# Modulated block: two-direction mLSTM, window pooling and squared-ReLU MLP

A Trainium2 kernel in Tile, and a series of changes to it. Each change is traced through the code, then its result is given.

The kernel keeps activations as transposed blocks of 128 channels by 384 tokens and multiplies them on the tensor engine as float32r high and low parts, with three products per weight tile accumulated in PSUM. Modulation vectors in `mod` come from `ada_w`, either by matmuls, as in `ada_mat` and `ada_eight`, or by vector-engine sums in `ada_vec`; these generators are stepped between the main products. Tiles come from tagged pools: eight PSUM banks of tag `ps`, 55 SBUF slots of tag `t`, and small rotating buffers for weights. The scheduling layer derives the waits from the tile accesses, while `manual_schedule` fixes program order on the engines it names.

## The kernel

This version passes the check below. Parts that the changes do not touch are left out, as marked.

~~~python
from contextlib import ExitStack
import concourse.bass as bass
import concourse.tile as tile
from concourse import mybir
from concourse._compat import with_exitstack
F32 = mybir.dt.float32
F32R = mybir.dt.float32r
AF = mybir.ActivationFunctionType
ALU = mybir.AluOpType
AX = mybir.AxisListType
P = 128
D = 2048
KT = D // P
NTOK = 384
NH = 8
M = 1024
DFF = 8192
EPS = 1e-6
WINDOWS = (2, 4, 8, 16)
GROUPS = ((0, 128), (128, 384))
C_ID, C_ONE, C_SEL, C_U, C_NU, C_L, C_NL, C_PC, C_PL = 0, 1, 2, 3, 4, 5, 6, 7, 11
N_CST = 15
N_SLOT = 55
N_W = 4
N_ADA = 4
N_E = 1
XT_AT = 0
ADA_STEPS = (4, 0, 4, 0, 0)
X_ORDER = "tatatatattaatabata"
N_X = 4
RATE_GF = 0.4
RATE_GS = 0.25
S_FIRST, S_LAST, N_LAST = 1, 6, 2
LAG = 4
RATES = (1.5, 1.3, 1.3)
GATE_AT = 1, 6, 10
@with_exitstack
def hymba_kernel(
    ctx: ExitStack,
    tc: tile.TileContext,
    x_prompt, x_sample, c, state_C, state_n, state_m, c_ctx, w_in, gate_bias, mlstm_norm_w,
    pool_w, pool_scale, w_out, ada_w, ada_b, norm_w, w1, w2, consts,
    y_prompt, y_sample, new_C, new_n, new_m,
):
    nc = tc.nc
    w_in, w_out, w1, w2, ada_w = w_in[0], w_out[0], w1[0], w2[0], ada_w[0]
    const = ctx.enter_context(tc.tile_pool(name="const", bufs=1))
    wp = ctx.enter_context(tc.tile_pool(name="wp", bufs=3))
    slots = ctx.enter_context(tc.tile_pool(name="slots", bufs=N_SLOT))
    ada_scope = ExitStack()
    adap = ada_scope.enter_context(tc.tile_pool(name="adap", bufs=1, side="right"))
    psum = ctx.enter_context(tc.tile_pool(name="psum", bufs=8, space=bass.MemoryType.PSUM))
    dram = ctx.enter_context(tc.tile_pool(name="dram", bufs=1, space=bass.MemoryType.DRAM))
    def slot(name, dt=F32):
        return slots.tile([P, 386], dt, tag="t", name=name)
    def bank(name):
        return psum.tile([P, 512], F32, tag="ps", name=name)
    cst = const.tile([P, 3, P], F32, name="cst")
    cs_src = consts.rearrange("p (n q) -> p n q", q=P)
    ident = cst[:, C_ID, :]
    ones = cst[:, C_ONE, :]
    cc = const.tile([P, 2, 16], F32, name="cc")
    vp_scope, pre_scope = ExitStack(), ExitStack()
    vp = vp_scope.enter_context(tc.tile_pool(name="vp", bufs=1))
    pre = pre_scope.enter_context(tc.tile_pool(name="pre", bufs=1))
    prm = pre.tile([P, 2, P], F32, name="prm")
    masks = vp.tile([P, N_CST - 3, P], F32, name="masks")
    vsb = [vp.tile([P, NH, 129], F32, name=f"v{i}") for i in range(3)]
    gsb = vp.tile([P, 3, 32], F32, name="gsb")
    x_tok = [pre.tile([P, D], F32, tag=f"x{i}", name=f"xtok{i}") for i in range(3)]
    for t, src in zip(x_tok, (x_prompt[0], x_sample[0, 0:128], x_sample[0, 128:256])):
        nc.sync.dma_start(t, src)
    nc.scalar.dma_start(cst[:, 0:3], cs_src[:, 0:3])
    nc.scalar.dma_start(cc[:, 0, :], c_ctx.rearrange("(p j) -> p j", j=16))
    nc.scalar.dma_start(cc[:, 1, :], c[0].rearrange("(p j) -> p j", j=16))
    nc.gpsimd.dma_start(prm[0:96, 1, :], ada_b[0].rearrange("(r p) -> r p", p=P))
    nc.gpsimd.dma_start(prm[0:64, 0, :], norm_w[0].rearrange("i (k p) -> (i k) p", p=P))
    nc.gpsimd.dma_start(prm[64:72, 0, :], mlstm_norm_w[0].rearrange("(k p) -> k p", p=P))
    nc.gpsimd.dma_start(prm[72:80, 0, :], pool_scale[0].rearrange("(k p) -> k p", p=P))
    gbias = const.tile([P, 32], F32, name="gbias")
    nc.gpsimd.dma_start(gbias, gate_bias[0].rearrange("g h -> (g h)").partition_broadcast(P))
    mprev = const.tile([40, 3], F32, name="mprev")
    nc.vector.memset(mprev, 0.0)
    for d in range(2):
        nc.gpsimd.dma_start(mprev[32 * d:32 * d + 8, 1 + d:2 + d], state_m[0, 0, d, :].unsqueeze(1))
    mhalf = const.tile([P, 8], F32, name="mhalf")
    nc.vector.memset(mhalf, -0.5)
    order = ExitStack()
    order.enter_context(tc.manual_schedule(engines={mybir.EngineType.PE, mybir.EngineType.DVE, mybir.EngineType.Activation}))
    cT = adap.tile([P, 16, 38], F32, name="cT")
    nc.vector.memset(cT, 0.0)
    sg = const.tile([P, 2, 16], F32, name="sg")
    nc.scalar.activation(sg, cc, AF.Exp, scale=-1.0)
    nc.vector.tensor_scalar(sg, sg, 1.0, None, op0=ALU.add)
    nc.vector.reciprocal(sg, sg)
    nc.vector.tensor_tensor(sg, cc, sg, op=ALU.mult)
    nc.vector.tensor_copy(cT[:, :, 6:8], sg.rearrange("p g j -> p j g"))
    prmT = const.tile([P, 176], F32, name="prmT")
# ... lines 99 to 102 left out
    def load_w(pieces, name, n=1024, after=(), later=None):
        raw = wp.tile([P, 1024], F32, tag="raw", name=f"raw_{name}", bufs=3)
        a = pieces[0][1].shape[1]
        rv = raw[:, 0:n].rearrange("p (a b) -> p a b", a=a)
        for off, src in pieces:
            load_w.ins = nc.sync.dma_start(rv[:, :, off:off + src.shape[2]], src).ins
        hi = wp.tile([P, 1024], F32R, tag="hi", name=f"hi_{name}", bufs=N_W)
        lo = wp.tile([P, 1024], F32R, tag="lo", name=f"lo_{name}", bufs=N_W)
        with ExitStack() as es:
            for ins in after:
                es.enter_context(tc.issue_after(ins))
            nc.scalar.activation(hi[:, 0:n], raw[:, 0:n], AF.Copy)
            low = lambda: nc.vector.tensor_tensor(lo[:, 0:n], raw[:, 0:n], hi[:, 0:n].bitcast(F32), op=ALU.subtract)
            if later is None:
                low()
            else:
                later.append(low)
        return (hi[:, 0:n].rearrange("p (a b) -> p a b", a=a), lo[:, 0:n].rearrange("p (a b) -> p a b", a=a))
    def mm3(ps, lh, ll, rh, rl, start, stop):
        nc.tensor.matmul(ps, lh, rh, start=start, stop=False)
        nc.tensor.matmul(ps, lh, rl, start=False, stop=False)
        mm3.ins = nc.tensor.matmul(ps, ll, rh, start=False, stop=stop).ins
    def wview(w):
        return w.rearrange("(k p) n -> p k n", p=P)
    class Feed:
        def __init__(self, gen, rate):
            self.gen, self.rate, self.due = gen, rate, 0.0
        def __call__(self):
            self.due += self.rate
            while self.due >= 1.0:
                self.due -= 1.0
                next(self.gen, None)
        def finish(self):
            for _ in self.gen:
                pass
    steps_done = []
    def gemm_T(w, cols, xs, n, evac, feeds=(), korder=(0, 1, 2, 3), name="g", hold=None):
        wv = wview(w)
        acc = {}
        for g, c0 in enumerate(cols):
            for o in range(2):
                acc[g, o] = bank(f"acc_{name}_{c0}_{o}")
# ... lines 145 to 159 left out
    def split_T(src, name, n=NTOK):
        hi, lo = slot(f"{name}h", F32R), slot(f"{name}l", F32R)
        nc.scalar.activation(hi[:, 0:n], src, AF.Copy)
        nc.vector.tensor_tensor(lo[:, 0:n], src, hi[:, 0:n].bitcast(F32), op=ALU.subtract)
        return hi, lo
    def rstd_cols(out, ss, n, scale):
        nc.vector.tensor_scalar(out, ss, scale, EPS, op0=ALU.mult, op1=ALU.add)
        nc.gpsimd.tensor_tensor(out, out, mhalf[:, 0:n], op=ALU.pow)
    def bcast_row(col, name, ps=None):
        dg = slot(f"dg_{name}")
        dgv = dg[:, 0:NTOK].rearrange("p (i t) -> p i t", t=P)
        nc.vector.tensor_tensor(dgv, ident.unsqueeze(1).to_broadcast([P, 3, P]), col.unsqueeze(2).to_broadcast([P, 3, P]), op=ALU.mult)
        ps = bank(f"bc_{name}") if ps is None else ps
        nc.tensor.matmul(ps[:, 0:NTOK], ones, dg[:, 0:NTOK], start=True, stop=True)
        return ps
    mod = const.tile([P, 6, KT, 2], F32, name="mod")
    aw = ada_w.rearrange("(p j) n -> p j n", j=16)
    def ada_gate(parts, raws):
        n = len(parts)
        ps = bank("ada_gate")
        for b, (i, k0, _) in enumerate(parts):
            j0 = 0
            while j0 < 16:
# ... lines 183 to 190 left out
                for j, slab in run:
                    g = j % 4
                    nc.tensor.matmul(ps[32 * g:32 * g + 32], cT[:, j, 6 - 2 * b:38 - 2 * b], slab,
                                     start=b == 0 and j < 4, stop=b == n - 1 and j >= 12)
                if b < n - 1 or j0 < 16:
                    yield
        yield from ada_rows(parts, ps)
    def ada_mat(parts, tags=("ada",), raws=None):
        n, nk = len(parts), parts[0][2]
        w, nj = nk * P, 8 // nk
        ps = bank(f"ada_{parts[0][0]}_{parts[0][1]}")
        for b, (i, k0, _) in enumerate(parts):
            c0 = i * D + k0 * P
            for j0 in range(0, 16, nj):
                tag = tags[b % len(tags)]
                raw = raws.pop(0) if raws else None
                if raw is None:
                    raw = (wp if tag == "lo" else adap).tile([P, nj, w], F32, tag=tag, name=f"ada_raw_{i}_{k0}_{j0}", bufs=N_W if tag == "lo" else N_ADA)
                    nc.sync.dma_start(raw, aw[:, j0:j0 + nj, c0:c0 + w])
                for a in range(nj):
                    j = j0 + a
                    g = j % 4
                    nc.tensor.matmul(ps[32 * g:32 * g + 32, 0:w], cT[:, j, 6 - 2 * b:38 - 2 * b], raw[:, a, :],
                                     start=b == 0 and j < 4, stop=b == n - 1 and j >= 12)
                if b < n - 1 or j0 + nj < 16:
                    yield
        yield from ada_rows(parts, ps)
    def ada_rows(parts, ps):
        n, nk = len(parts), parts[0][2]
        w = nk * P
        sb = adap.tile([P, 512], F32, tag="adasb", name=f"ada_sb_{parts[0][0]}_{parts[0][1]}", bufs=1)
        with tc.high_priority():
            nc.scalar.activation(sb[:, 0:w], ps[:, 0:w], AF.Copy)
        yield
        at = 256 if w <= 256 else 0
        for k in range(nk):
            nc.tensor.matmul(ps[:, at + 8 * k:at + 8 * k + 2 * n], sb[:, k * P:(k + 1) * P], cst[:, C_SEL, 0:2 * n], start=True, stop=True)
        for b, (i, k0, _) in enumerate(parts):
            ada_finish(i, k0, nk, ps[:, at:at + 8 * nk].rearrange("p (k r) -> p k r", r=8)[:, :, 2 * b:2 * b + 2])
        yield
    def ada_finish(i, k0, nk, ps):
        v = mod[:, i, k0:k0 + nk, :]
        nc.vector.tensor_tensor(
            v, ps,
            abias[:, i, k0:k0 + nk].unsqueeze(2).to_broadcast([P, nk, 2]), op=ALU.add)
        if i in (1, 4):
            w = nw[:, i // 2, k0:k0 + nk].unsqueeze(2).to_broadcast([P, nk, 2])
            nc.vector.scalar_tensor_tensor(v, v, 1.0, w, op0=ALU.add, op1=ALU.mult)
        elif i in (2, 5):
            w = nw[:, 1 if i == 2 else 3, k0:k0 + nk].unsqueeze(2).to_broadcast([P, nk, 2])
            nc.vector.tensor_tensor(v, v, w, op=ALU.mult)
    vec = {}
    def ada_vec(i, c, n):
        acc = vec["acc"].tile([P, 2, n], F32, tag="adaacc", name=f"ada_acc_{i}_{c}", bufs=1)
        c0, nj = i * D + c, vec["slab"] // n
        def load(t):
            raw = vec["pool"].tile([P, nj, n], F32, tag="ada", name=f"ada_raw_{i}_{c}_{t}", bufs=vec["bufs"])
            nc.sync.dma_start(raw, aw[:, nj * t:nj * t + nj, c0:c0 + n])
            return raw
        beside = vec.get("beside", {})
        raw = load(0)
        yield
        for t in range(16 // nj):
            if t in beside:
                next(beside[t], None)
            ahead = load(t + 1) if t < 16 // nj - 1 else None
            for a in range(nj):
                for g in range(2):
                    cj = sg[:, g, nj * t + a:nj * t + a + 1]
                    if t == 0 and a == 0:
                        nc.vector.tensor_scalar(acc[:, g, :], raw[:, a, :], cj, None, op0=ALU.mult)
                    else:
                        nc.vector.scalar_tensor_tensor(acc[:, g, :], raw[:, a, :], cj, acc[:, g, :], op0=ALU.mult, op1=ALU.add)
            raw = ahead
            if ahead is not None:
                yield
        yield
        w = n // 2
        nk = w // P
        if "end" in beside:
            next(beside["end"], None)
        ps = bank(f"adav_{i}_{c}")
        for h in range(2):
            for g in range(2):
                r = 32 * (2 * h + g)
                nc.tensor.matmul(ps[r:r + 32, 0:w], ones[:, 0:32], acc[:, g, h * w:(h + 1) * w], start=True, stop=True)
        sb = vec["pool"].tile([P, 512], F32, tag="adasb", name=f"adav_sb_{i}_{c}", bufs=1)
        nc.scalar.activation(sb[:, 0:w], ps[:, 0:w], AF.Copy)
        yield
        pf = bank(f"adaf_{i}_{c}")
        for k in range(nk):
            nc.tensor.matmul(pf[:, 4 * k:4 + 4 * k], sb[:, k * P:(k + 1) * P], ident[:, 0:P:32], start=True, stop=True)
        for h in range(2):
            ada_finish(i, c // P + nk * h, nk, pf[:, 0:4 * nk].rearrange("p (k r) -> p k r", r=4)[:, :, 2 * h:2 * h + 2])
        yield
    ksteps = [(k, 2) for k in range(0, KT, 2)]
    NS = len(ksteps)
    def first_ada():
        for k0, nk in ksteps:
            if k0 == 0:
                yield from ada_mat([(1, k0, nk)])
                yield from ada_mat([(0, k0, nk)], ("lo",))
            elif k0 == 2:
                yield from ada_mat([(0, k0, nk), (1, k0, nk)])
            else:
                yield from ada_eight(k0)
    def ada_eight(k0):
        ps = bank(f"ada_{k0}")
        raws = []
        for m in (3, 3, 2):
            for _ in range(m):
                i, j0 = divmod(4 * len(raws), 16)
                raw = (spare.pop(0) if len(raws) < 4 else
                       adap.tile([P, 4, 256], F32, tag="ada", name=f"ada_raw_{i}_{k0}_{j0}", bufs=N_ADA))
                if len(raws) < 4:
                    spare.append(raw)
                nc.sync.dma_start(raw, aw[:, j0:j0 + 4, i * D + k0 * P:i * D + k0 * P + 256])
                raws.append(raw)
            if m == 3:
                yield
        for b, i in enumerate((0, 1)):
            for j in range(16):
                g = j % 4
                nc.tensor.matmul(ps[32 * g:32 * g + 32, 0:256], cT[:, j, 6 - 2 * b:38 - 2 * b], raws[4 * i + j // 4][:, j % 4, :],
                                 start=b == 0 and j < 4, stop=b == 1 and j >= 12)
        yield from ada_rows([(0, k0, 2), (1, k0, 2)], ps)
    ada0 = first_ada()
    pp = bank("pp")
    nc.tensor.transpose(pp[:, 0:96], prm[0:96, 1, :], ident[0:96, 0:96])
    nc.tensor.transpose(pp[:, 96:176], prm[0:80, 0, :], ident[0:80, 0:80])
    nc.vector.tensor_copy(prmT[:, 80:176], pp[:, 0:96])
    nc.vector.tensor_copy(prmT[:, 0:80], pp[:, 96:176])
    ssq = const.tile([P, 3, 2], F32, name="ssq")
    junk = wp.tile([P, 1024], F32, tag="hi", name="junk", bufs=N_W)
    rx = const.tile([P, 3], F32, name="rx")
# ... lines 326 to 328 left out
    xT_dram = dram.tile([P, KT, NTOK], F32, name="xT_dram")
    xT = []
    rbc = pre.tile([P, NTOK], F32, name="rbc")
    ss = const.tile([P, 3], F32, name="ss")
    nc.vector.tensor_reduce(ss, ssq, axis=AX.X, op=ALU.add)
    rstd_cols(rx, ss, 3, 1.0 / D)
    xt_late = []
    def transpose_x(k, later=False):
        ps = bank(f"xt_{k}")
        for i in range(3):
            nc.tensor.transpose(ps[:, i * P:(i + 1) * P], x_tok[i][:, k * P:(k + 1) * P], ident)
        t = slot(f"xT{k}")
        xT.append(t)
        def copy():
            if k % 2:
                nc.scalar.activation(t[:, 0:NTOK], ps[:, 0:NTOK], AF.Copy)
            else:
                nc.vector.tensor_copy(t[:, 0:NTOK], ps[:, 0:NTOK])
        if later:
            xt_late.append(copy)
        else:
            copy()
    for op in X_ORDER:
        if op == "t":
            transpose_x(len(xT))
        elif op == "a":
            next(ada0)
        else:
            nc.vector.tensor_copy(rbc, bcast_row(rx, "rx")[:, 0:NTOK])
    h = []
    wv_in = wview(w_in)
    U0, V0 = 4 * M + 32, 2 * M
    u_sb = [pre.tile([P, D], F32, tag=f"x{i}", name=f"u{i}") for i in range(3)]
    spare = [t.rearrange("p (j c) -> p j c", c=256) for t in (*(t[:, M:] for t in u_sb), masks[:, 0:8].rearrange("p n q -> p (n q)"))]
    for i in range(3):
        nc.gpsimd.memset(vsb[i][:, :, 128:129], 1.0)
    chunks = [("u", 0, 512), ("u", 512, 512), ("v", 0, 3), ("v", 3, 3), ("v", 6, 2)]
    def make_h(s, between=None):
        ts = []
        for k in range(ksteps[s][0], sum(ksteps[s])):
            t, hi, lo = slot(f"hm{k}"), slot(f"hh{k}", F32R), slot(f"hl{k}", F32R)
            ts.append((k, t, hi, lo))
            for g, (a, b) in enumerate(GROUPS):
                nc.vector.scalar_tensor_tensor(t[:, a:b], xT[k][:, a:b], mod[:, 1, k, g:g + 1], rbc[:, a:b], op0=ALU.mult, op1=ALU.mult)
        if between is not None:
            between()
        for k, t, hi, lo in ts:
            for g, (a, b) in enumerate(GROUPS):
                i1 = nc.scalar.activation(hi[:, a:b], t[:, a:b], AF.Identity, bias=mod[:, 0, k, g:g + 1])
                i2 = nc.vector.scalar_tensor_tensor(lo[:, a:b], t[:, a:b], mod[:, 0, k, g:g + 1], hi[:, a:b].bitcast(F32), op0=ALU.add, op1=ALU.subtract)
            h.append((hi, lo))
        return i1.ins, i2.ins
    def load_chunk(s, ci, after=(), later=None):
        kind, c0, w = chunks[ci]
        ks = slice(ksteps[s][0], sum(ksteps[s]))
        if kind == "u":
            n, pieces = w, [(0, wv_in[:, ks, U0 + c0:U0 + c0 + w])]
        else:
            n, pieces = w * P, [(0, wv_in[:, ks, V0 + c0 * P:V0 + (c0 + w) * P])]
            if c0 == 6:
                pieces.append((n, wv_in[:, ks, 4 * M:4 * M + 32]))
                n += 32
        return load_w(pieces, f"{kind}_{c0}_{s}", ksteps[s][1] * n, after, later) + (n,)
    lo_later = []
    w_first = load_chunk(0, 0, later=lo_later)
    def shift_rows():
        for _ in range(2):
            transpose_x(len(xT), True)
        next(ada0)
        for _ in range(2):
            transpose_x(len(xT), True)
    h_ins = make_h(0, shift_rows)
    lo_later[0]()
    for copy in xt_late:
        copy()
    order.close()
    order2 = ExitStack()
    order2.enter_context(tc.manual_schedule(engines={mybir.EngineType.PE}))
    for s in range(NS):
        for ci, (kind, c0, w) in enumerate(chunks):
            k0, nk = ksteps[s]
            hi, lo, n = w_first if s == 0 and ci < 2 else load_chunk(s, ci, h_ins if s == 0 else ())
            if s == NS - 1 and ci == 4:
                with tc.issue_after(load_w.ins):
                    nc.sync.dma_start(masks, cs_src[:, 3:N_CST])
            acc = [bank(f"{kind}_{c0}_{s}_{i}") for i in range(3)]
            ways = ((0, 0), (1, 0), (0, 1))
            for ps in [ways[n:n + 1] for n in range(3)] if s == ci == 0 else [ways]:
                for k in range(nk):
                    for i in range(3):
                        for a, b in ps:
                            nc.tensor.matmul(acc[i][:, 0:n], h[k0 + k][a][:, i * P:(i + 1) * P], (hi, lo)[b][:, k, :],
                                             start=k == 0 and a + b == 0, stop=k == nk - 1 and b == 1)
                    if ci == 3 and k == 0:
                        next(ada0, None)
            if s == ci == 0:
                w_first = load_chunk(0, 1, h_ins)
            if s == 0 and ci == XT_AT:
                while len(xT) < KT:
                    transpose_x(len(xT))
            for _ in range((ADA_STEPS if s == 0 else (1, 1, 1, 0, 0))[ci]):
                next(ada0, None)
            if ci == 3 and s < NS - 1:
                make_h(s + 1)
            for i in range(3):
                if kind == "u":
                    dst, src = u_sb[i][:, c0:c0 + w], acc[i][:, 0:n]
                else:
                    dst, src = vsb[i][:, c0:c0 + w, 0:128], acc[i][:, 0:w * P].rearrange("p (h e) -> p h e", e=P)
                if s == 0:
                    nc.scalar.activation(dst, src, AF.Copy)
                else:
                    nc.vector.tensor_tensor(dst, src, dst, op=ALU.add)
                if kind == "v" and c0 == 6:
                    nc.vector.tensor_tensor(gsb[:, i, :], acc[i][:, w * P:n], gbias if s == 0 else gsb[:, i, :], op=ALU.add)
    order2.close()
    hx = lambda k: h[k]
    mix = [None] * KT
    def pooling():
        for gi in range(4):
            ph = []
            for ct in range(2):
                ps = bank(f"pool_{gi}_{ct}")
                for i in range(3):
                    c0 = gi * 256 + ct * P
                    nc.tensor.matmul(ps[:, i * P:(i + 1) * P], u_sb[i][:, c0:c0 + P], masks[:, (C_PC if i == 0 else C_PL) + gi - 3, :], start=True, stop=True)
                ph.append(split_T(ps[:, 0:NTOK], f"p{gi}{ct}"))
            hi, lo = load_w([(0, pool_w[0, gi].rearrange("(k p) n -> p k n", p=P))], f"pw{gi}", n=512)
            yield
            for dt_ in range(2):
                ps = bank(f"poolo_{gi}_{dt_}")
                for ct in range(2):
                    s = slice(dt_ * P, (dt_ + 1) * P)
# ... lines 462 to 469 left out
    acol = vp.tile([P, 3, 2, 8], F32, name="acol")
    ecol = vp.tile([P, 3, 8, 2], F32, name="ecol")
    gcol = vp.tile([P, 3, 2, 8], F32, name="gcol")
    glast = vp.tile([P, 40], F32, name="glast")
    nT = vp.tile([P, 16], F32, name="nT")
    mrow = vp.tile([104, 3, P], F32R, name="mrow")
    pick = vp.tile([104, 40], F32R, name="pick")
    def gates():
        lf = vp.tile([P, 3, 2, 8], F32, name="lf")
        lt = vp.tile([P, 3, 2, 8], F32, name="lt")
        n_in = vp.tile([16, P], F32, name="n_in")
        nc.gpsimd.dma_start(n_in, state_n[0, 0].rearrange("d h e -> (d h) e"))
        gv = gsb.rearrange("p i (d q h) -> p i d q h", d=2, q=2)
        fg = gv[:, :, :, 1, :]
# ... lines 484 to 491 left out
        for t in (aS, bS, mS):
            nc.gpsimd.memset(t, 0.0)
        nc.vector.scalar_tensor_tensor(pick, ident[0:104, 0:40], -1.0, ident[0:104, 64:104], op0=ALU.mult, op1=ALU.subtract)
        yield
        ps_a, ps_b = bank("ps_a"), bank("ps_b")
        tri = ((C_U, C_NU), (C_L, C_NL))
        for i in range(3):
# ... lines 499 to 512 left out
        mnew = vp.tile([40, 1], F32, name="mnew")
# ... lines 514 to 532 left out
        gd = vp.tile([40, 40], F32, name="gd")
# ... lines 534 to 553 left out
    QS = 128.0 ** -0.5
    nout = vp.tile([P, 2, 8], F32, name="nout")
    ssh = vp.tile([P, 3, 8], F32, name="ssh")
    rsh = vp.tile([P, 3, 8], F32, name="rsh")
    def evac_q(t, ps):
        s = slot(f"q{t}")
        nc.scalar.activation(s[:, 0:NTOK], ps[:, 0:NTOK], AF.Copy, scale=QS)
        q_sb[t] = s
    def evac_k(t, ps):
        s = slot(f"k{t}")
        nc.scalar.activation(s[:, 0:NTOK], ps[:, 0:NTOK], AF.Copy)
        k_sb[t - 8] = s
    def attention(hp):
        h0 = 2 * hp
        C0, C1, hss = {}, {}, {}
        e = att.tile([P, 2, 2, 3, P], F32, tag="e", name=f"e_{hp}", bufs=N_E)
        for d in range(2):
            t = att.tile([P, 2, 129], F32, tag="C", name=f"C0_{hp}_{d}", bufs=5)
# ... lines 572 to 574 left out
        ws4 = att.tile([P, 4, 2], F32, tag="ws", name=f"ws_{hp}")
        steps = ((0, 0), (0, 1), (1, 0), (2, 1))
        def decays(d, hl):
            ps = bank(f"mb_{hp}_{d}_{hl}")
            c = 32 * d + h0 + hl
            nc.tensor.matmul(ps[:, 0:NTOK].rearrange("p (i t) -> p i t", t=P), pick[:, c:c + 1].to_broadcast([104, P]), mrow, start=True, stop=True)
            for i in range(3):
                nc.scalar.activation(e[:, d, hl, i, :], ps[:, i * P:(i + 1) * P], AF.Exp, bias=acol[:, i, d, h0 + hl:h0 + hl + 1])
# ... lines 583 to 592 left out
        def scores(i, sp):
            for hl in range(2):
                nc.tensor.matmul(sp[:, hl * P:(hl + 1) * P], k_sb[h0 + hl][:, i * P:(i + 1) * P], q_sb[h0 + hl][:, i * P:(i + 1) * P], start=True, stop=True)
        def keys(i, sp):
            for hl in range(2):
                nc.tensor.transpose(sp[:, hl * P:(hl + 1) * P], k_sb[h0 + hl][:, i * P:(i + 1) * P], ident)
        def weigh(i, sp):
            v = e[:, :, :, i, :]
            nc.vector.tensor_tensor(v, sp.rearrange("p (h t) -> p h t", t=P).unsqueeze(1).to_broadcast([P, 2, 2, P]), v, op=ALU.mult)
        def weighted(i, d, sp):
            ws = ws4[:, steps.index((i, d))]
            wk = att.tile([P, 2, P], F32, tag="wk", name=f"wk_{hp}_{i}_{d}", bufs=4)
            for hl in range(2):
                nc.scalar.activation(wk[:, hl, :], sp[:, hl * P:(hl + 1) * P], AF.Copy, scale=ws[:, hl:hl + 1])
            return wk
        def update(i, d, wk):
            out = att.tile([P, 2, 129], F32, tag="C", name=f"C1_{hp}_{i}_{d}", bufs=5)
# ... lines 610 to 619 left out
        def outputs(i):
            hs = att.tile([P, 2, P], F32, tag="hs", name=f"hs_{hp}_{i}", bufs=3)
            for hl in range(2):
# ... lines 623 to 627 left out
                if i > 0:
                    pi = bank(f"inter_{hp}_{i}_{hl}")
                    iv = pi[:, 0:260].rearrange("p (d e) -> p d e", e=130)[:, :, 0:129]
                    intra, num = num, att.tile([P, 2, 129], F32, tag="num", name=f"nsb_{hp}_{i}_{hl}", bufs=2)
# ... lines 632 to 637 left out
                unread = (num if i > 0 else att.tile([P, 2, 129], F32, tag="num", name=f"sq_{hp}_{hl}", bufs=2))[:, 1, 0:128]
                dn = att.tile([P, 2], F32, tag="dn", name=f"dn_{hp}_{i}_{hl}", bufs=4)
# ... lines 640 to 685 left out
    def mid_vec():
        for i, q in ((4, 0), (4, 1), (3, 0), (3, 1), (2, 0)):
            yield from ada_vec(i, 1024 * q, 1024)
    ada2 = Feed(mid_vec(), RATES[0])
    def qk(g, feeds):
        gemm_T(w_in, [g * 256], hx, NTOK, evac_q, feeds, name="q")
        gemm_T(w_in, [M + g * 256], hx, NTOK, evac_k, feeds, name="k")
    def store_xT():
        for k in range(KT):
            with tc.issue_after(load_w.ins):
                nc.sync.dma_start(xT_dram[:, k, :], xT[k][:, 0:NTOK])
            yield
# ... lines 698 to 706 left out
    accp = acc_scope.enter_context(tc.tile_pool(name="accp", bufs=1, side="right", reuse_waits="tile"))
    vec.update(pool=adap, acc=accp, slab=1024, bufs=N_ADA)
    att = att_scope.enter_context(tc.tile_pool(name="att", bufs=2, reuse_waits="tile"))
    gslab = att.tile([P, 1, 512], F32, name="gslab", bufs=1)
# ... lines 711 to 718 left out
    def evac_o(t, ps):
        hd = t - 24
        s = slot(f"sig{hd}")[:, 0:NTOK]
        nc.scalar.activation(s, ps[:, 0:NTOK], AF.Sigmoid)
        nc.vector.tensor_tensor(mix[hd][:, 0:NTOK], mix[hd][:, 0:NTOK], s, op=ALU.mult)
    def split_pool():
        for k in range(8, 16):
            mixs[k] = split_T(mix[k][:, 0:NTOK], f"mx{k}")
            mix[k] = None
            yield
# ... lines 729 to 735 left out
    n_o = vp.tile([16, P], F32, name="n_o")
# ... lines 737 to 742 left out
    mlp = ctx.enter_context(tc.tile_pool(name="mlp", bufs=2, reuse_waits="tile"))
    y = [mlp.tile([P, D], F32, name=f"y{i}", bufs=1) for i in range(3)]
    xb_scope = ExitStack()
    xbp = xb_scope.enter_context(tc.tile_pool(name="xbp", bufs=1, side="right", reuse_waits="tile"))
# ... lines 747 to 751 left out
    def accumulate_sq(src, acc, first, name):
        if first:
            nc.scalar.activation(acc[:, 0:NTOK], src, AF.Square)
        else:
            t = slot(f"sq_{name}")
            nc.scalar.activation(t[:, 0:NTOK], src, AF.Square)
            nc.vector.tensor_tensor(acc[:, 0:NTOK], acc[:, 0:NTOK], t[:, 0:NTOK], op=ALU.add)
    def evac_mo(t, ps):
        if t < KT - 2:
            accumulate_sq(ps[:, 0:NTOK], sqa, t == 0, f"mo{t}")
        else:
            sqs.append(slot(f"sq_mo{t}"))
            with tc.high_priority():
                nc.scalar.activation(sqs[-1][:, 0:NTOK], ps[:, 0:NTOK], AF.Square)
        mo[t] = ps
        for u in ((t,) if t < KT - 2 else () if t == KT - 2 else (KT - 2, KT - 1)):
            m = slot(f"mo{u}")
            nc.scalar.activation(m[:, 0:NTOK], mo[u][:, 0:NTOK], AF.Copy)
            mo[u] = m
# ... lines 771 to 780 left out
    for _ in mat:
        pass
    vec.pop("beside")
    def token_rstd_rows(accs, name, between=None):
        ps = bank(f"tr_{name}")
        na = len(accs)
        for n, acc in enumerate(accs):
            for i in range(3):
                token_rstd_rows.ins = nc.tensor.matmul(
                    ps[:, 496 + 3 * n + i:497 + 3 * n + i], acc[:, i * P:(i + 1) * P], ones[:, 0:1], start=True, stop=True).ins
        r = const.tile([P, 3], F32, name=f"r_{name}")
        if na == 1:
            rstd_cols(r, ps[:, 496:499], 3, 1.0 / D)
        else:
            nc.vector.tensor_reduce(r, ps[:, 496:496 + 3 * na].rearrange("p (n i) -> p i n", i=3), axis=AX.X, op=ALU.add)
            rstd_cols(r, r, 3, 1.0 / D)
        if between is not None:
            between()
        return bcast_row(r, name, ps)
    gf_dram = dram.tile([32, P], F32, name="gf_dram")
    def norm_h2():
        for k, (hi, lo) in enumerate(h2):
            t = mlp.tile([P, NTOK], F32, tag="z", name=f"h2n{k}", bufs=4)
            nc.vector.tensor_tensor(t, hi[:, 0:NTOK].bitcast(F32), lo[:, 0:NTOK].bitcast(F32), op=ALU.add)
            nc.vector.tensor_tensor(t, t, r2bc, op=ALU.mult)
            for g, (a, b) in enumerate(GROUPS):
                sh = mod[:, 3, k, g:g + 1]
                nc.scalar.activation(hi[:, a:b], t[:, a:b], AF.Identity, bias=sh)
                nc.vector.scalar_tensor_tensor(lo[:, a:b], t[:, a:b], sh, hi[:, a:b].bitcast(F32), op0=ALU.add, op1=ALU.subtract)
            yield
    z_even = []
    def evac_pair(t, ps):
        z = relu_first(t, ps) if t < 10 else mlp.tile([P, NTOK], F32, tag="z", name=f"z{t}", bufs=4)
# ... lines 814 to 816 left out
        if t % 2 == 0:
            z_even.append(z)
            return
        z0, s = z_even.pop(), mlp.tile([P, NTOK], F32, tag="z", name=f"s{t}", bufs=4)
        a11, a21, a12, a22 = z0[:, P:2 * P], z0[:, 2 * P:], z[:, P:2 * P], z[:, 2 * P:]
# ... lines 822 to 826 left out
        else:
            s3, d = mlp.tile([P, NTOK], F32, tag="z", name=f"d{t}", bufs=4), slot(f"hd{t}", F32R)
# ... lines 829 to 837 left out
    def gate_f():
        yield from ada_mat([(5, 0, 2), (5, 2, 2)], raws=early)
        for q in (1, 2, 3):
            yield from ada_vec(5, 512 * q, 512)
            if q == 1:
                vec["half"] = True
                while vec["half"]:
                    yield
        ps = bank("gfT")
        t = slot("gfT")[0:32, 0:P]
        nc.tensor.transpose(ps[0:32, 0:P], mod[:, 5].rearrange("p k g -> p (k g)"), ident)
        nc.vector.tensor_copy(t, ps[0:32, 0:P])
        nc.gpsimd.dma_start(gf_dram, t)
        yield
    xr = []
    for k in range(KT):
        xr.append(slot(f"xTr{k}"))
        nc.gpsimd.dma_start(xr[k][:, 0:NTOK], xT_dram[:, k, :])
    gfg = gate_f()
    def fill():
        with tc.issue_after(token_rstd_rows.ins):
            for _ in range(4):
                next(gfg)
    with tc.manual_schedule(engines={mybir.EngineType.PE}):
        r1bc = token_rstd_rows([sqa, sqs[0], sqs[1]], "r1", fill)
        fill()
    sqb = slot("sqb")
    h2 = []
    x1_dram = dram.tile([3, 4, 32, D], F32, name="x1_dram")
    x1_blk = x1_dram.rearrange("i q t c -> t (i q) c")
    def make_h2(k):
        if k < KT - N_X:
            hi, lo = slot(f"h2h{k}", F32R), slot(f"h2l{k}", F32R)
        else:
            hi, lo = (mlp.tile([P, 386], F32R, name=f"h2{c}{k}", bufs=1) for c in "hl")
        m = mo[k]
        for g, (a, b) in enumerate(GROUPS):
            nc.vector.scalar_tensor_tensor(m[:, a:b], m[:, a:b], mod[:, 2, k, g:g + 1], r1bc[:, a:b], op0=ALU.mult, op1=ALU.mult)
        nc.vector.tensor_tensor(m[:, 0:NTOK], xr[k][:, 0:NTOK], m[:, 0:NTOK], op=ALU.add)
        for g, (a, b) in enumerate(GROUPS):
            sc = mod[:, 4, k, g:g + 1]
            i1 = nc.scalar.activation(hi[:, a:b], m[:, a:b], AF.Copy, scale=sc)
# ... lines 880 to 882 left out
        nc.vector.tensor_tensor(lo[:, 384:386], mod[:, 3, k, :], hi[:, 384:386].bitcast(F32), op=ALU.subtract)
        h2.append((hi, lo))
    def hx2(k):
        while len(h2) <= k:
            make_h2(len(h2))
        return h2[k]
    def square_x1(k, eng):
        if k == 0:
            nc.scalar.activation(sqb[:, 0:NTOK], mo[k][:, 0:NTOK], AF.Square)
            return
        t = slot(f"sq_x1{k}")
        nc.scalar.activation(t[:, 0:NTOK], mo[k][:, 0:NTOK], AF.Square)
        eng.tensor_tensor(sqb[:, 0:NTOK], sqb[:, 0:NTOK], t[:, 0:NTOK], op=ALU.add)
    def store_x1():
        for k in range(KT):
            t = xbp.tile([P, NTOK], F32, tag="x1b", name=f"x1b{k}", bufs=2)
            nc.vector.transpose(t, mo[k][:, 0:NTOK])
            for b in range(4):
                c0 = k * P + 32 * b
                nc.gpsimd.dma_start(x1_blk[:, :, c0:c0 + 32], t[32 * b:32 * b + 32, :].rearrange("p (s c) -> p s c", c=32))
            mo[k] = None
            yield
    hid = {}
    r2bc = const.tile([P, NTOK], F32, name="r2bc")
    def relu_first(t, ps):
        z = mlp.tile([P, NTOK], F32, tag="z", name=f"z{t}", bufs=4)
        bz = mlp.tile([P, 2], F32, tag="bz", name=f"bz{t}")
        nc.vector.tensor_copy(bz, ps[:, 384:386])
        nc.vector.tensor_tensor(z, ps[:, 0:NTOK], r2bc, op=ALU.mult)
        for g, (a, b) in enumerate(GROUPS):
            nc.scalar.activation(z[:, a:b], z[:, a:b], AF.Relu, bias=bz[:, g:g + 1])
        return z
    def evac_hid(t, ps):
        z = relu_first(t, ps)
        nc.vector.tensor_tensor(z, z, z, op=ALU.mult)
        hid[t] = split_T(z, f"hid{t}")
    w2v = wview(w2)
    def mlp_mm(acc, k, t, xh, xl, hi, lo, ch):
        s = slice(t * P, (t + 1) * P)
        nc.tensor.matmul(acc, xh[:, s], hi, start=k == 8 * ch, stop=False)
        nc.tensor.matmul(acc, xh[:, s], lo, start=False, stop=False)
        nc.tensor.matmul(acc, xl[:, s], hi, start=False, stop=k == 8 * ch + 7)
# ... lines 925 to 966 left out
    def gate_late():
        while True:
            with tc.issue_after(late[0]):
                if next(gfg, "end") == "end":
                    return
            yield
# ... lines 973 to 978 left out
    def load_tail():
        for a, b in pieces:
            for g in range(2):
                gf[g, a] = slot(f"gf{g}_{a}")
                nc.gpsimd.dma_start(
                    gf[g, a][:, 0:b - a].rearrange("p (k c) -> p k c", c=P),
                    gf_dram.rearrange("(k g) c -> g k c", g=2)[g, a // P:b // P].partition_broadcast(P))
        for i in range(3):
            for a, b in pieces:
                x1t[i, a] = slot(f"x1t{i}_{a}")
                nc.gpsimd.dma_start(x1t[i, a][:, 0:b - a], x1_dram[i].rearrange("q t c -> (q t) c")[:, a:b])
    ssy = mlp.tile([P, 3, 5], F32, name="ssy", bufs=1)
    ry = mlp.tile([P, 3], F32, name="ry", bufs=1)
    def done(i, a, b, side=iter(())):
        jk = vec["pool"].tile([P, 512], F32, tag="adasb", name=f"jky{i}_{a}")
        n = a // 512 + (a % 512 > 0)
        nc.scalar.activation(jk[:, 0:b - a], y[i][:, a:b], AF.Square, accum_out=ssy[:, i, n:n + 1])
        next(side, None)
        for c, d in pieces:
            lo, hi = max(a, c), min(b, d)
            if lo < hi:
                nc.vector.tensor_tensor(y[i][:, lo:hi], y[i][:, lo:hi], gf[min(i, 1), c][:, lo - c:hi - c], op=ALU.mult)
    def norm_y(i, n):
        r = ry[:, i:i + 1]
        nc.vector.tensor_reduce(r, ssy[:, i, 0:n], axis=AX.X, op=ALU.add)
        rstd_cols(r, r, 1, 1.0 / D)
    def residual(i):
        dst = y_prompt[0] if i == 0 else y_sample[0, (i - 1) * P:i * P]
        for n, (a, b) in enumerate(pieces):
            nc.vector.scalar_tensor_tensor(y[i][:, a:b], y[i][:, a:b], ry[:, i:i + 1], x1t[i, a][:, 0:b - a], op0=ALU.mult, op1=ALU.add)
            (nc.sync if n % 2 else nc.scalar).dma_start(dst[:, a:b], y[i][:, a:b])
            yield
# ... lines 1011 to 1033 left out
    def mlp_seven(ch, n, strp, r16, r7, feeds=()):
        k0, c0, first = 8 * ch, 512 * n, ch == S_FIRST
        raws = {}
        for m, (r, c) in enumerate(((0, 0), (1, 0), (1, 1), (0, 1))):
            pool, tag = ((wp, "raw"), (strp, "raw2"))[m % 2]
            raws[r, c] = pool.tile([P, 1024], F32, tag=tag, name=f"w2_{ch}_{n}_{r}{c}", bufs=3 - m % 2)
# ... lines 1040 to 1043 left out
        def split(raw, name):
            hi = wp.tile([P, 1024], F32R, tag="hi", name=f"hi_{ch}_{n}_{name}", bufs=N_W)
            lo = wp.tile([P, 1024], F32R, tag="lo", name=f"lo_{ch}_{n}_{name}", bufs=N_W)
            nc.scalar.activation(hi, raw, AF.Copy)
            nc.vector.tensor_tensor(lo, raw, hi.bitcast(F32), op=ALU.subtract)
            return hi, lo
        def product(m, half, row, tok, w, start=True, stop=True, js=range(4)):
            acc = banks[m][:, 256 * half:256 * half + 256]
            for j in js:
# ... lines 1053 to 1064 left out
        def add(dst, m, half=None):
            src = banks[m] if half is None else banks[m][:, 256 * half:256 * half + 256]
            nc.vector.tensor_tensor(dst, src, dst, op=ALU.add)
# ... lines 1068 to 1104 left out
    def seven_done(n, r16, r7):
        tt = nc.vector.tensor_tensor
        ys = [y[i][:, 512 * n:512 * n + 512] for i in range(3)]
        r1, r6, v = r16[:, n, 0:256], r16[:, n, 256:], r7[:, n]
        tt(ys[1][:, 0:256], ys[1][:, 0:256], r1, op=ALU.add)
        tt(r6, r6, r1, op=ALU.add)
        tt(v, v, r6, op=ALU.add)
        tt(r6, r6, ys[2][:, 256:], op=ALU.add)
        tt(ys[1][:, 256:], ys[1][:, 256:], r6, op=ALU.add)
        y2 = ys[2].rearrange("p (a q) -> p a q", a=2)
        tt(y2, y2, v.unsqueeze(1).to_broadcast([P, 2, 256]), op=ALU.add)
    def w1_group(g, feeds=(), n=NTOK):
        gemm_T(w1, [grp(g)], hx2, n, evac_pair, feeds, name="w1")
    for ch in range(8):
# ... lines 1119 to 1124 left out
        elif ch <= S_LAST:
            if ch == S_FIRST:
# ... lines 1127 to 1132 left out
                strp = str_scope.enter_context(tc.tile_pool(name="strp", bufs=1, side="right", reuse_waits="tile"))
                vec.update(pool=strp, acc=strp, slab=512, bufs=3, half=False)
                ff.rate = RATE_GS
                r16, r7 = strp.tile([P, 4, 512], F32, name="r16"), strp.tile([P, 4, 256], F32, name="r7")
# ... lines 1137 to 1150 left out
            def done_late():
                for n in range(N_LAST):
                    seven_done(n, r16, r7)
                    yield
                    for i in range(3):
                        done(i, 512 * n, 512 * n + 512)
                        yield
# ... lines 1158 to 1184 left out
_INS = ['x_prompt', 'x_sample', 'c', 'state_C', 'state_n', 'state_m', 'c_ctx', 'w_in', 'gate_bias', 'mlstm_norm_w',
        'pool_w', 'pool_scale', 'w_out', 'ada_w', 'ada_b', 'norm_w', 'w1', 'w2', 'consts']
_OUTS = [((1, 128, 2048), 'float32'), ((1, 256, 2048), 'float32'), ((1, 1, 2, 8, 128, 128), 'float32'),
         ((1, 1, 2, 8, 128), 'float32'), ((1, 1, 2, 8), 'float32')]
def kernel(**inputs):
# ... lines 1190 to 1197 left out
    for name in _INS:
        a = _np.ascontiguousarray(inputs[name])
        arrays[f"in_{name}_dram"] = a
        args.append(nc.dram_tensor(f"in_{name}_dram", a.shape, _mybir.dt.from_np(a.dtype), kind="ExternalInput").ap())
    for i, (shape, dtype) in enumerate(_OUTS):
        dt = _mybir.dt.from_np(_np.dtype(dtype))
        args.append(nc.dram_tensor(f"out_{i}_dram", shape, dt, kind="ExternalOutput").ap())
# ... lines 1205 to 1209 left out
~~~

## The check

Each version is built for the chip and then run in the instruction-level simulator with its race detector on. The run must end, and the outputs must be finite and agree with the reference within bounds. A version can fail by a data race (a PSUM bank conflict among them), a semaphore race, a deadlock, NaN or inf, wrong values, a read of memory that it has not written, or a refusal by the build. The simulator fills memory that was never written with NaN and refuses most reads of bytes that still belong to an earlier tile. Tile gives a tile its slot at its first write; tiles of one tag take their slots in the order in which the code first writes them, while other ready work may be reordered; a deadlock over slots is found when the kernel is built.

## Change 1, to the kernel above

This one passes the check and is taken as given; some later changes start from it.

~~~diff
--- before.py
+++ after.py
@@ -65,18 +65,18 @@
     pre = pre_scope.enter_context(tc.tile_pool(name="pre", bufs=1))
     prm = pre.tile([P, 2, P], F32, name="prm")
     masks = vp.tile([P, N_CST - 3, P], F32, name="masks")
+    nc.scalar.dma_start(cc[:, 0, :], c_ctx.rearrange("(p j) -> p j", j=16))
+    nc.scalar.dma_start(cc[:, 1, :], c[0].rearrange("(p j) -> p j", j=16))
+    nc.scalar.dma_start(cst[:, 0:3], cs_src[:, 0:3])
     vsb = [vp.tile([P, NH, 129], F32, name=f"v{i}") for i in range(3)]
     gsb = vp.tile([P, 3, 32], F32, name="gsb")
     x_tok = [pre.tile([P, D], F32, tag=f"x{i}", name=f"xtok{i}") for i in range(3)]
     for t, src in zip(x_tok, (x_prompt[0], x_sample[0, 0:128], x_sample[0, 128:256])):
         nc.sync.dma_start(t, src)
-    nc.scalar.dma_start(cst[:, 0:3], cs_src[:, 0:3])
-    nc.scalar.dma_start(cc[:, 0, :], c_ctx.rearrange("(p j) -> p j", j=16))
-    nc.scalar.dma_start(cc[:, 1, :], c[0].rearrange("(p j) -> p j", j=16))
-    nc.gpsimd.dma_start(prm[0:96, 1, :], ada_b[0].rearrange("(r p) -> r p", p=P))
-    nc.gpsimd.dma_start(prm[0:64, 0, :], norm_w[0].rearrange("i (k p) -> (i k) p", p=P))
-    nc.gpsimd.dma_start(prm[64:72, 0, :], mlstm_norm_w[0].rearrange("(k p) -> k p", p=P))
-    nc.gpsimd.dma_start(prm[72:80, 0, :], pool_scale[0].rearrange("(k p) -> k p", p=P))
+    nc.scalar.dma_start(prm[0:96, 1, :], ada_b[0].rearrange("(r p) -> r p", p=P))
+    nc.scalar.dma_start(prm[0:64, 0, :], norm_w[0].rearrange("i (k p) -> (i k) p", p=P))
+    nc.scalar.dma_start(prm[64:72, 0, :], mlstm_norm_w[0].rearrange("(k p) -> k p", p=P))
+    nc.scalar.dma_start(prm[72:80, 0, :], pool_scale[0].rearrange("(k p) -> k p", p=P))
     gbias = const.tile([P, 32], F32, name="gbias")
     nc.gpsimd.dma_start(gbias, gate_bias[0].rearrange("g h -> (g h)").partition_broadcast(P))
     mprev = const.tile([40, 3], F32, name="mprev")
~~~

## Change 2, on top of change 1

~~~diff
--- before.py
+++ after.py
@@ -239,7 +239,7 @@
         elif i in (2, 5):
             w = nw[:, 1 if i == 2 else 3, k0:k0 + nk].unsqueeze(2).to_broadcast([P, nk, 2])
             nc.vector.tensor_tensor(v, v, w, op=ALU.mult)
-    vec = {}
+    vec, turned = {}, []
     def ada_vec(i, c, n):
         acc = vec["acc"].tile([P, 2, n], F32, tag="adaacc", name=f"ada_acc_{i}_{c}", bufs=1)
         c0, nj = i * D + c, vec["slab"] // n
@@ -277,6 +277,16 @@
         sb = vec["pool"].tile([P, 512], F32, tag="adasb", name=f"adav_sb_{i}_{c}", bufs=1)
         nc.scalar.activation(sb[:, 0:w], ps[:, 0:w], AF.Copy)
         yield
+        if i != 2:
+            cols = const.tile([P, 8, 2], F32, tag="cols", name=f"adac_{i}_{c}", bufs=1)[:, 0:2 * nk]
+            rows = dram.tile([2 * n // P, P], F32, name=f"adar_{i}_{c}")
+            for h in range(2):
+                nc.gpsimd.dma_start(rows[2 * nk * h:2 * nk * h + 2 * nk].rearrange("(k g) p -> g k p", g=2),
+                                    sb[64 * h:64 * h + 64:32, 0:w].rearrange("g (k p) -> g k p", p=P))
+            with nc.allow_non_contiguous_dma(reason="rows to columns"):
+                nc.gpsimd.dma_start(cols.rearrange("p k g -> p (k g)"), rows.rearrange("r p -> p r"))
+            turned.append(lambda: ada_finish(i, c // P, 2 * nk, cols))
+            return
         pf = bank(f"adaf_{i}_{c}")
         for k in range(nk):
             nc.tensor.matmul(pf[:, 4 * k:4 + 4 * k], sb[:, k * P:(k + 1) * P], ident[:, 0:P:32], start=True, stop=True)
@@ -843,6 +853,7 @@
                 vec["half"] = True
                 while vec["half"]:
                     yield
+        turned.pop()()
         ps = bank("gfT")
         t = slot("gfT")[0:32, 0:P]
         nc.tensor.transpose(ps[0:32, 0:P], mod[:, 5].rearrange("p k g -> p (k g)"), ident)
~~~

For every `i` but 2, `ada_vec` now turns its rows into columns through `rows` in DRAM and `cols`, and leaves `ada_finish` to a closure in `turned`, which `gate_f` pops. Two things are to be checked: whether `cols` receives its columns in the block and group order that `ada_finish` expects, and whether every closure in `turned` runs before its part of `mod` is read and its `cols` is replaced.

At `n` = 1024, `w` is 512 and `nk` is 4. Row 8h + 2k + g of `rows` comes from partition 64h + 32g of `sb`, where `r = 32 * (2 * h + g)` put half h of group g. Read back by `"r p -> p r"`, it becomes column 2(4h + k) + g of `cols`, which is block 4h + k, group g. That is the order `ada_finish` takes, so the layout holds.

`mid_vec` appends four closures, two each for parts 4 and 3, and `gate_f` appends three for part 5. The only pop is the single `turned.pop()()` in `gate_f`, which takes the last of the seven. The closures of parts 4 and 3 never run. `make_h2` then reads `sc = mod[:, 4, k, g:g + 1]` as the scale of an activation, and `ada_finish` has never written that column.

Blocks 4 to 11 of `mod[:, 5]` are also unwritten. That read comes later: `gate_f` spins on `while vec["half"]:` until the `S_FIRST` trip, while trip 0, before `S_FIRST`, already needs `hid` from `w1` products, which take `hx2` and so `make_h2`.

Verdict: it reads memory that it has not written, or goes out of bounds.

Result: the version read memory that it had not written, or went out of bounds.

~~~text
RuntimeError: Attempt to read data for sbuf tensor mod_118 (id: 23) accessed memory that's uninitialized
~~~

## Change 3, to the kernel above

~~~diff
--- before.py
+++ after.py
@@ -24,9 +24,8 @@
 N_W = 4
 N_ADA = 4
 N_E = 1
-XT_AT = 0
-ADA_STEPS = (4, 0, 4, 0, 0)
-X_ORDER = "tatatatattaatabata"
+ADA_STEPS = (3, 2, 3, 0, 0)
+X_ORDER = "ttatatabata"
 N_X = 4
 RATE_GF = 0.4
 RATE_GS = 0.25
@@ -288,8 +287,9 @@
     def first_ada():
         for k0, nk in ksteps:
             if k0 == 0:
-                yield from ada_mat([(1, k0, nk)])
-                yield from ada_mat([(0, k0, nk)], ("lo",))
+                for k in range(nk):
+                    yield from ada_mat([(1, k, 1)])
+                    yield from ada_mat([(0, k, 1)], ("lo",))
             elif k0 == 2:
                 yield from ada_mat([(0, k0, nk), (1, k0, nk)])
             else:
@@ -363,9 +363,9 @@
     for i in range(3):
         nc.gpsimd.memset(vsb[i][:, :, 128:129], 1.0)
     chunks = [("u", 0, 512), ("u", 512, 512), ("v", 0, 3), ("v", 3, 3), ("v", 6, 2)]
-    def make_h(s, between=None):
+    def make_h(ks, between=None):
         ts = []
-        for k in range(ksteps[s][0], sum(ksteps[s])):
+        for k in ks:
             t, hi, lo = slot(f"hm{k}"), slot(f"hh{k}", F32R), slot(f"hl{k}", F32R)
             ts.append((k, t, hi, lo))
             for g, (a, b) in enumerate(GROUPS):
@@ -389,47 +389,63 @@
                 pieces.append((n, wv_in[:, ks, 4 * M:4 * M + 32]))
                 n += 32
         return load_w(pieces, f"{kind}_{c0}_{s}", ksteps[s][1] * n, after, later) + (n,)
-    lo_later = []
-    w_first = load_chunk(0, 0, later=lo_later)
-    def shift_rows():
-        for _ in range(2):
+    def shift_rows(before, behind):
+        for _ in range(before):
             transpose_x(len(xT), True)
         next(ada0)
-        for _ in range(2):
+        for _ in range(behind):
             transpose_x(len(xT), True)
-    h_ins = make_h(0, shift_rows)
+    def chunk_mm(acc, n, w, k0, ks, nk, by_way):
+        ways = ((0, 0), (1, 0), (0, 1))
+        for ps in [ways[m:m + 1] for m in range(3)] if by_way else [ways]:
+            for k in ks:
+                for i in range(3):
+                    for a, b in ps:
+                        nc.tensor.matmul(acc[i][:, 0:n], h[k0 + k][a][:, i * P:(i + 1) * P], w[b][:, k, :],
+                                         start=k == 0 and a + b == 0, stop=k == nk - 1 and b == 1)
+                yield
+    lo_later = []
+    w_first = [load_chunk(0, 0, later=lo_later)]
+    h_ins = make_h([0], lambda: shift_rows(1, 1))
     lo_later[0]()
     for copy in xt_late:
         copy()
+    del xt_late[:]
     order.close()
     order2 = ExitStack()
     order2.enter_context(tc.manual_schedule(engines={mybir.EngineType.PE}))
+    w_first.append(load_chunk(0, 1, h_ins))
+    acc_first = []
+    for ci in range(2):
+        kind, c0, w = chunks[ci]
+        acc_first.append([bank(f"{kind}_{c0}_0_{i}") for i in range(3)])
+        for _ in chunk_mm(acc_first[ci], w, w_first[ci], 0, [0], 2, True):
+            pass
+        for _ in range(2 if ci == 0 else 3):
+            next(ada0)
+        if ci:
+            h_ins = make_h([1], lambda: shift_rows(3, 2))
+            for copy in xt_late:
+                copy()
     for s in range(NS):
         for ci, (kind, c0, w) in enumerate(chunks):
             k0, nk = ksteps[s]
-            hi, lo, n = w_first if s == 0 and ci < 2 else load_chunk(s, ci, h_ins if s == 0 else ())
+            early = s == 0 and ci < 2
+            hi, lo, n = w_first[ci] if early else load_chunk(s, ci, h_ins if s == 0 else ())
             if s == NS - 1 and ci == 4:
                 with tc.issue_after(load_w.ins):
                     nc.sync.dma_start(masks, cs_src[:, 3:N_CST])
-            acc = [bank(f"{kind}_{c0}_{s}_{i}") for i in range(3)]
-            ways = ((0, 0), (1, 0), (0, 1))
-            for ps in [ways[n:n + 1] for n in range(3)] if s == ci == 0 else [ways]:
-                for k in range(nk):
-                    for i in range(3):
-                        for a, b in ps:
-                            nc.tensor.matmul(acc[i][:, 0:n], h[k0 + k][a][:, i * P:(i + 1) * P], (hi, lo)[b][:, k, :],
-                                             start=k == 0 and a + b == 0, stop=k == nk - 1 and b == 1)
-                    if ci == 3 and k == 0:
-                        next(ada0, None)
-            if s == ci == 0:
-                w_first = load_chunk(0, 1, h_ins)
-            if s == 0 and ci == XT_AT:
+            acc = acc_first[ci] if early else [bank(f"{kind}_{c0}_{s}_{i}") for i in range(3)]
+            for k, _ in enumerate(chunk_mm(acc, n, (hi, lo), k0, [1] if early else range(nk), nk, early)):
+                if ci == 3 and k == 0:
+                    next(ada0, None)
+            if s == 0 and ci == 1:
                 while len(xT) < KT:
                     transpose_x(len(xT))
             for _ in range((ADA_STEPS if s == 0 else (1, 1, 1, 0, 0))[ci]):
                 next(ada0, None)
             if ci == 3 and s < NS - 1:
-                make_h(s + 1)
+                make_h(range(ksteps[s + 1][0], sum(ksteps[s + 1])))
             for i in range(3):
                 if kind == "u":
                     dst, src = u_sb[i][:, c0:c0 + w], acc[i][:, 0:n]
~~~

The change splits the first k-step in two, so that the first two chunks multiply `h[0]` into `acc_first` before `h[1]` is made, and re-times `ada0` and the transposes. Two things are to be checked: whether each `copy` in `xt_late` runs only while its `ps` holds its transpose, and whether the eight `psum` banks suffice in PE order while `acc_first` holds six.

`transpose_x` gives each `copy` its own `ps` and slot. `shift_rows(1, 1)` appends the copies of blocks 5 and 6, which run before `del xt_late[:]`; `shift_rows(3, 2)` appends 7 to 11. Each runs once, and a bank is kept until its copy has read it, so the first place holds.

`acc_first` keeps six banks until the products of `h[1]`, later in PE order. One-block `ada_mat` calls take three steps, and `ada0` has made 5 + 1 + 2 + 3 = 11, so the fourth call's bank is open: seven. Transpose 7 takes the eighth, and transpose 8 needs another.

Transpose 7's bank waits for its copy, the first write of a slot of tag `t`. Such first writes keep code order, and `hi` and `lo` of `make_h([1]` come earlier. They need `mod[:, 0, k, g:g + 1]` for block 1, which step twelve finishes. With PE in manual order, step twelve's products stand behind transposes 8 and 9. Transpose 8 thus waits on copy 7, copy 7 on `hi`, `hi` on step twelve, and step twelve on transpose 8.

Verdict: it deadlocks.

Result: the version deadlocked.

~~~text
DeadlockException: Deadlock detected!
Tile xt_8_350 (needed by I-351, InstMatmult from kernel.py::339) is waiting for a slot of tag 'ps' of pool 'psum' (bufs=8); all of that tag's slots are held by ada_0_1_317, u_0_0_0_267, u_0_0_1_268, u_0_0_2_269, u_512_0_0_302, u_512_0_1_303, u_512_0_2_304, xt_7_345.
Tile ada_raw_1_2_0_451 (needed by I-452, InstDMACopy from kernel.py::208) is waiting for a slot of tag 'ada' of pool 'adap' (bufs=4); all of that tag's slots are held by ada_raw_0_2_0_391, ada_raw_0_2_12_445, ada_raw_0_2_4_397, ada_raw_0_2_8_403.
Tile raw_u_0_1_597 (needed by I-598, InstDMACopy from kernel.py::107) is waiting for a slot of tag 'raw' of pool 'wp' (bufs=3); all of that tag's slots are held by raw_v_0_0_460, raw_v_3_0_510, raw_v_6_0_563.
[cut]
~~~

## Change 4, on top of change 1

~~~diff
--- before.py
+++ after.py
@@ -239,7 +239,7 @@
         elif i in (2, 5):
             w = nw[:, 1 if i == 2 else 3, k0:k0 + nk].unsqueeze(2).to_broadcast([P, nk, 2])
             nc.vector.tensor_tensor(v, v, w, op=ALU.mult)
-    vec = {}
+    vec, turned = {}, []
     def ada_vec(i, c, n):
         acc = vec["acc"].tile([P, 2, n], F32, tag="adaacc", name=f"ada_acc_{i}_{c}", bufs=1)
         c0, nj = i * D + c, vec["slab"] // n
@@ -251,6 +251,8 @@
         raw = load(0)
         yield
         for t in range(16 // nj):
+            if t == 5 and turned:
+                turned.pop()()
             if t in beside:
                 next(beside[t], None)
             ahead = load(t + 1) if t < 16 // nj - 1 else None
@@ -277,6 +279,16 @@
         sb = vec["pool"].tile([P, 512], F32, tag="adasb", name=f"adav_sb_{i}_{c}", bufs=1)
         nc.scalar.activation(sb[:, 0:w], ps[:, 0:w], AF.Copy)
         yield
+        if i != 2:
+            cols = const.tile([P, 8, 2], F32, tag="cols", name=f"adac_{i}_{c}", bufs=1)[:, 0:2 * nk]
+            rows = dram.tile([2 * n // P, P], F32, name=f"adar_{i}_{c}")
+            for h in range(2):
+                nc.gpsimd.dma_start(rows[2 * nk * h:2 * nk * h + 2 * nk].rearrange("(k g) p -> g k p", g=2),
+                                    sb[64 * h:64 * h + 64:32, 0:w].rearrange("g (k p) -> g k p", p=P))
+            with nc.allow_non_contiguous_dma(reason="rows to columns"):
+                nc.gpsimd.dma_start(cols.rearrange("p k g -> p (k g)"), rows.rearrange("r p -> p r"))
+            turned.append(lambda: ada_finish(i, c // P, 2 * nk, cols))
+            return
         pf = bank(f"adaf_{i}_{c}")
         for k in range(nk):
             nc.tensor.matmul(pf[:, 4 * k:4 + 4 * k], sb[:, k * P:(k + 1) * P], ident[:, 0:P:32], start=True, stop=True)
@@ -843,6 +855,7 @@
                 vec["half"] = True
                 while vec["half"]:
                     yield
+        turned.pop()()
         ps = bank("gfT")
         t = slot("gfT")[0:32, 0:P]
         nc.tensor.transpose(ps[0:32, 0:P], mod[:, 5].rearrange("p k g -> p (k g)"), ident)
~~~

For every `i` but 2, `ada_vec` now turns rows into columns through DRAM and defers `ada_finish` to a closure in `turned`, popped at `t == 5` of a later `ada_vec` or at the end of `gate_f`. Two things are to be checked: whether each closure runs before `cols` is taken by the next call, and whether every part of `mod` is finished before its first reader.

In `mid_vec`, `n` and `slab` are 1024, so each call makes 16 trips and reaches `t == 5`. The call for (4, 1) pops the closure of (4, 0), (3, 0) pops (4, 1), (3, 1) pops (3, 0), and (2, 0) pops (3, 1) and appends none. Quarters 2 and 3 of `gate_f` run under `slab=512` with `n` = 512, again 16 trips, and pop quarters 1 and 2. Each call first writes its own `cols` after its last trip, so the earlier closure's read of the single buffer is already in the program, and the new load waits for it.

`make_h2` reads `mod[:, 2, k, g:g + 1]` before parts 4 and 3. Blocks 0 to 7 of part 2 come from (2, 0), the last call of `mid_vec`, whose trip 5 ran the last of those four closures. For part 5, `ada_mat` fills blocks 0 to 3, the two pops fill 4 to 11, and `turned.pop()()` fills 12 to 15 just before the transpose for `gfT`. Seven closures meet seven pops. `rows` is a tile, so the load into `cols` waits for both stores into it, and each `ada_finish` waits for that load.

Verdict: it passes the check.

Result: the version passed the check.

## Change 5, on top of change 4

~~~diff
--- before.py
+++ after.py
@@ -855,7 +855,6 @@
                 vec["half"] = True
                 while vec["half"]:
                     yield
-        turned.pop()()
         ps = bank("gfT")
         t = slot("gfT")[0:32, 0:P]
         nc.tensor.transpose(ps[0:32, 0:P], mod[:, 5].rearrange("p k g -> p (k g)"), ident)
~~~

The change removes the `turned.pop()()` that stood in `gate_f` before the `gfT` bank, leaving the pop at `t == 5` in `ada_vec` as the only one. Two things are to be checked: whether each closure in `turned` meets a later `ada_vec` call that pops it, and whether all of `mod[:, 5]` is written before the transpose into `gfT` reads it.

In `mid_vec` each call makes 16 trips and pops its predecessor's closure at `t == 5`. The call for (2, 0) pops that of (3, 1) and appends none, so `turned` is then empty. In `gate_f`, quarter 2 pops the closure of quarter 1, and quarter 3 pops that of quarter 2. Quarter 3 appends its own closure after its last trip. `for q in (1, 2, 3):` then ends, and no `yield` stands between that append and the transpose, so nothing can pop it in time.

`ada_mat([(5, 0, 2), (5, 2, 2)], raws=early)` fills blocks 0 to 3 of `mod[:, 5]`, and the two popped closures fill blocks 4 to 11. Blocks 12 to 15 exist only in `cols`. The transpose reads all 16 blocks times two groups, 32 columns, and columns 24 to 31 were never written. Their NaN fill becomes rows 24 to 31 of `ps[0:32, 0:P]`, which `nc.vector.tensor_copy(t, ps[0:32, 0:P])` then reads. These rows are the gate of the last 512 channels.

Verdict: it produces NaN or inf.

Result: the version produced NaN or inf.

~~~text
NonfiniteError: gfT_13107 has 1024 nan elements, 25%
~~~

## Change 6, to the kernel above

~~~diff
--- before.py
+++ after.py
@@ -24,9 +24,8 @@
 N_W = 4
 N_ADA = 4
 N_E = 1
-XT_AT = 0
-ADA_STEPS = (4, 0, 4, 0, 0)
-X_ORDER = "tatatatattaatabata"
+ADA_STEPS = (3, 2, 3, 0, 0)
+X_ORDER = "ttatatabata"
 N_X = 4
 RATE_GF = 0.4
 RATE_GS = 0.25
@@ -288,8 +287,9 @@
     def first_ada():
         for k0, nk in ksteps:
             if k0 == 0:
-                yield from ada_mat([(1, k0, nk)])
-                yield from ada_mat([(0, k0, nk)], ("lo",))
+                for k in range(nk):
+                    yield from ada_mat([(1, k, 1)])
+                    yield from ada_mat([(0, k, 1)], ("lo",))
             elif k0 == 2:
                 yield from ada_mat([(0, k0, nk), (1, k0, nk)])
             else:
@@ -363,9 +363,9 @@
     for i in range(3):
         nc.gpsimd.memset(vsb[i][:, :, 128:129], 1.0)
     chunks = [("u", 0, 512), ("u", 512, 512), ("v", 0, 3), ("v", 3, 3), ("v", 6, 2)]
-    def make_h(s, between=None):
+    def make_h(ks, between=None):
         ts = []
-        for k in range(ksteps[s][0], sum(ksteps[s])):
+        for k in ks:
             t, hi, lo = slot(f"hm{k}"), slot(f"hh{k}", F32R), slot(f"hl{k}", F32R)
             ts.append((k, t, hi, lo))
             for g, (a, b) in enumerate(GROUPS):
@@ -389,47 +389,62 @@
                 pieces.append((n, wv_in[:, ks, 4 * M:4 * M + 32]))
                 n += 32
         return load_w(pieces, f"{kind}_{c0}_{s}", ksteps[s][1] * n, after, later) + (n,)
-    lo_later = []
-    w_first = load_chunk(0, 0, later=lo_later)
-    def shift_rows():
-        for _ in range(2):
+    def shift_rows(before, behind):
+        for _ in range(before):
             transpose_x(len(xT), True)
         next(ada0)
-        for _ in range(2):
+        for _ in range(behind):
             transpose_x(len(xT), True)
-    h_ins = make_h(0, shift_rows)
+    def chunk_mm(acc, n, w, k0, ks, nk, by_way):
+        ways = ((0, 0), (1, 0), (0, 1))
+        for ps in [ways[m:m + 1] for m in range(3)] if by_way else [ways]:
+            for k in ks:
+                for i in range(3):
+                    for a, b in ps:
+                        nc.tensor.matmul(acc[i][:, 0:n], h[k0 + k][a][:, i * P:(i + 1) * P], w[b][:, k, :],
+                                         start=k == 0 and a + b == 0, stop=k == nk - 1 and b == 1)
+                yield
+    lo_later = []
+    w_first = [load_chunk(0, 0, later=lo_later)]
+    h_ins = make_h([0], lambda: shift_rows(1, 1))
     lo_later[0]()
     for copy in xt_late:
         copy()
     order.close()
     order2 = ExitStack()
     order2.enter_context(tc.manual_schedule(engines={mybir.EngineType.PE}))
+    w_first.append(load_chunk(0, 1, h_ins))
+    acc_first = []
+    for ci in range(2):
+        kind, c0, w = chunks[ci]
+        acc_first.append([bank(f"{kind}_{c0}_0_{i}") for i in range(3)])
+        for _ in chunk_mm(acc_first[ci], w, w_first[ci], 0, [0], 2, True):
+            pass
+        for _ in range(2 if ci == 0 else 3):
+            next(ada0)
+        if ci:
+            h_ins = make_h([1], lambda: shift_rows(3, 2))
+            for copy in xt_late:
+                copy()
     for s in range(NS):
         for ci, (kind, c0, w) in enumerate(chunks):
             k0, nk = ksteps[s]
-            hi, lo, n = w_first if s == 0 and ci < 2 else load_chunk(s, ci, h_ins if s == 0 else ())
+            early = s == 0 and ci < 2
+            hi, lo, n = w_first[ci] if early else load_chunk(s, ci, h_ins if s == 0 else ())
             if s == NS - 1 and ci == 4:
                 with tc.issue_after(load_w.ins):
                     nc.sync.dma_start(masks, cs_src[:, 3:N_CST])
-            acc = [bank(f"{kind}_{c0}_{s}_{i}") for i in range(3)]
-            ways = ((0, 0), (1, 0), (0, 1))
-            for ps in [ways[n:n + 1] for n in range(3)] if s == ci == 0 else [ways]:
-                for k in range(nk):
-                    for i in range(3):
-                        for a, b in ps:
-                            nc.tensor.matmul(acc[i][:, 0:n], h[k0 + k][a][:, i * P:(i + 1) * P], (hi, lo)[b][:, k, :],
-                                             start=k == 0 and a + b == 0, stop=k == nk - 1 and b == 1)
-                    if ci == 3 and k == 0:
-                        next(ada0, None)
-            if s == ci == 0:
-                w_first = load_chunk(0, 1, h_ins)
-            if s == 0 and ci == XT_AT:
+            acc = acc_first[ci] if early else [bank(f"{kind}_{c0}_{s}_{i}") for i in range(3)]
+            for k, _ in enumerate(chunk_mm(acc, n, (hi, lo), k0, [1] if early else range(nk), nk, early)):
+                if ci == 3 and k == 0:
+                    next(ada0, None)
+            if s == 0 and ci == 1:
                 while len(xT) < KT:
                     transpose_x(len(xT))
             for _ in range((ADA_STEPS if s == 0 else (1, 1, 1, 0, 0))[ci]):
                 next(ada0, None)
             if ci == 3 and s < NS - 1:
-                make_h(s + 1)
+                make_h(range(ksteps[s + 1][0], sum(ksteps[s + 1])))
             for i in range(3):
                 if kind == "u":
                     dst, src = u_sb[i][:, c0:c0 + w], acc[i][:, 0:n]
~~~

The change splits the first k-step in two, with the first two chunks multiplying `h[0]` into `acc_first` before `h[1]` is made, and runs the `xt_late` copies after each of two `make_h` calls. Two things are to be checked: whether `ada0` has finished the `mod` columns that each `make_h` reads, and whether every `copy` run from `xt_late` reads a `ps` that still owns its bank.

A one-block `ada_mat` takes three steps, the third with `ada_finish`. `X_ORDER` makes five and `shift_rows(1, 1)` the sixth, so parts 1 and 0 of block 0 precede their readers in `make_h([0]`. Five more steps finish part 1 of block 1 at the ninth, and the twelfth, inside `shift_rows(3, 2)`, finishes part 0 ahead of `hi`. In code order the first place holds.

`xt_late` is never emptied, so copies 5 and 6 are written twice. A bank is kept until its last access, so both repeats read their own transposes. Neither is a first write of its slot, and `order` is closed by then, so they may run early and give their banks back.

Copy 7 is different. `acc_first` holds six banks, the fourth `ada_mat` call one, and transpose 7 the eighth; transpose 8 needs another. Copy 7 first writes a slot of tag `t`, behind `hi` and `lo` of block 1 in code order. Those need step twelve, whose products follow transposes 8 and 9 in PE's manual order. So transpose 8 waits on copy 7, copy 7 on `hi`, `hi` on step twelve, and step twelve on transpose 8.

Verdict: it deadlocks.

Result: the version deadlocked.

~~~text
DeadlockException: Deadlock detected!
Tile xt_8_350 (needed by I-351, InstMatmult from kernel.py::339) is waiting for a slot of tag 'ps' of pool 'psum' (bufs=8); all of that tag's slots are held by ada_0_1_317, u_0_0_0_267, u_0_0_1_268, u_0_0_2_269, u_512_0_0_302, u_512_0_1_303, u_512_0_2_304, xt_7_345.
Tile ada_raw_1_2_0_453 (needed by I-454, InstDMACopy from kernel.py::208) is waiting for a slot of tag 'ada' of pool 'adap' (bufs=4); all of that tag's slots are held by ada_raw_0_2_0_393, ada_raw_0_2_12_447, ada_raw_0_2_4_399, ada_raw_0_2_8_405.
Tile raw_u_0_1_599 (needed by I-600, InstDMACopy from kernel.py::107) is waiting for a slot of tag 'raw' of pool 'wp' (bufs=3); all of that tag's slots are held by raw_v_0_0_462, raw_v_3_0_512, raw_v_6_0_565.
[cut]
~~~
